# A change to a kernel

A Trainium2 kernel in Tile. Each change is traced through the code before it is run; then its result is given, and at the end why.

## The inputs

From the reference program:

~~~python
D_MODEL = 1024
BATCH = 1
SEQ = 512
DEPTH = 2
SC_WIDTH = D_MODEL // 2
SC_KERNEL = 3
MLA_HEADS = 8
MLA_NOPE = 64
MLA_ROPE = 32
MLA_V = 64
MLA_Q_RANK = 384
MLA_KV_RANK = 256
ROPE_BASE = 10000.0
Q_BLOCK = 128
IN_COLS = 3 * SC_WIDTH + MLA_Q_RANK + MLA_KV_RANK + MLA_ROPE
MIX_WIDTH = SC_WIDTH + MLA_HEADS * MLA_V
CONF_KERNEL = 31
CONF_WIDTH = D_MODEL
D_FF = 4 * D_MODEL
N_EVEN = (DEPTH + 1) // 2
N_ODD = DEPTH // 2
EPS = 1e-6
kernel_name = "hybrid_shortconv_mla_conformer_encoder"
_drawn_inputs = setup_inputs
def setup_inputs(seed: int = 0) -> dict:
    key = jax.random.key(seed)
    ks = jax.random.split(key, 24)
    def nrm(k, shape, fan_in):
        return jax.random.normal(k, shape, jnp.float32) * (fan_in ** -0.5)
    def gain(k, shape):
        return 1.0 + 0.05 * jax.random.normal(k, shape, jnp.float32)
    def bias(k, shape):
        return 0.02 * jax.random.normal(k, shape, jnp.float32)
    x = jax.random.normal(ks[0], (BATCH, SEQ, D_MODEL), jnp.float32)
    offsets = jax.random.randint(ks[1], (BATCH, 1), 0, SEQ, dtype=jnp.int32)
    positions = jnp.arange(SEQ, dtype=jnp.int32)[None, :] + offsets
    return {
        "x": x,
        "positions": positions,
        "sandwich_gains": gain(ks[2], (DEPTH, 4, D_MODEL)),
        "even_w_in": nrm(ks[3], (N_EVEN, D_MODEL, IN_COLS), D_MODEL),
        "even_sc_kernel": nrm(ks[4], (N_EVEN, SC_KERNEL, SC_WIDTH), SC_KERNEL),
        "even_q_norm": gain(ks[5], (N_EVEN, MLA_Q_RANK)),
        "even_w_uq": nrm(ks[6], (N_EVEN, MLA_Q_RANK, MLA_HEADS * (MLA_NOPE + MLA_ROPE)), MLA_Q_RANK),
        "even_kv_norm": gain(ks[7], (N_EVEN, MLA_KV_RANK)),
        "even_w_ukv": nrm(ks[8], (N_EVEN, MLA_KV_RANK, MLA_HEADS * (MLA_NOPE + MLA_V)), MLA_KV_RANK),
        "even_w_out": nrm(ks[9], (N_EVEN, MIX_WIDTH, D_MODEL), MIX_WIDTH),
        "odd_w_pw1": nrm(ks[10], (N_ODD, D_MODEL, 2 * CONF_WIDTH), D_MODEL),
        "odd_b_pw1": bias(ks[11], (N_ODD, 2 * CONF_WIDTH)),
        "odd_w_dw": nrm(ks[12], (N_ODD, CONF_KERNEL, CONF_WIDTH), CONF_KERNEL),
        "odd_b_dw": bias(ks[13], (N_ODD, CONF_WIDTH)),
        "odd_ln_g": gain(ks[14], (N_ODD, CONF_WIDTH)),
        "odd_ln_b": bias(ks[15], (N_ODD, CONF_WIDTH)),
        "odd_w_pw2": nrm(ks[16], (N_ODD, CONF_WIDTH, D_MODEL), CONF_WIDTH),
        "odd_b_pw2": bias(ks[17], (N_ODD, D_MODEL)),
        "mlp_w1": nrm(ks[18], (DEPTH, D_MODEL, D_FF), D_MODEL),
        "mlp_w2": nrm(ks[19], (DEPTH, D_FF, D_MODEL), D_FF),
    }
def setup_inputs(seed=0):
    import zlib
    import numpy as np
    out = dict(_drawn_inputs(seed))
    spreads = {}
    factors = {'even_q_norm': 8.0,
     'even_kv_norm': 8.0,
     'odd_b_pw1': 5.112,
     'odd_b_dw': 2.779,
     'odd_ln_b': 5.453,
     'odd_b_pw2': 3.38}
    for name, (base, spread) in spreads.items():
        noise = np.random.default_rng([zlib.crc32(name.encode()), seed]).standard_normal(out[name].shape)
        drawn = base * np.exp(spread * noise) if base else spread * noise
        out[name] = __import__('jax').numpy.asarray(drawn.astype(out[name].dtype))
    for name, factor in factors.items():
        out[name] = (out[name] * factor).astype(out[name].dtype)
    return out
~~~

## The kernel

This version passes the check below. Parts that the changes do not touch are left out, as marked.

~~~python
from contextlib import ExitStack
import numpy as np
import concourse.bass as bass
import concourse.tile as tile
from concourse import mybir
from concourse._compat import with_exitstack
F32 = mybir.dt.float32
F32R = mybir.dt.float32r
I32 = mybir.dt.int32
AF = mybir.ActivationFunctionType
ALU = mybir.AluOpType
AX = mybir.AxisListType
P = 128
T = 512
D = 1024
NC = D // P
NB = T // P
H = 8
NOPE = 64
ROPE = 32
EPS = 1e-6
SCALE = float((NOPE + ROPE) ** -0.5)
CK = 31
HALO = CK // 2
UW = T + 2 * HALO + 2
# ... lines 26 to 33 stand in the diff
TWO_PI = 2.0 * np.pi
C1 = 6.28125
C2 = float(np.float32(np.round((TWO_PI - C1) * 2.0**21) / 2.0**21))
C3 = float(np.float32(TWO_PI - C1 - C2))
PI_DOWN = 3.1415925
V_GAIN = 0
V_QN = V_GAIN + 64
V_KVN = V_QN + 3
V_SC = V_KVN + 2
V_BPW1 = V_SC + 12
V_BDW = V_BPW1 + 16
V_LNG = V_BDW + 8
V_LNB = V_LNG + 8
V_BPW2 = V_LNB + 8
V_DW = V_BPW2 + 8
NV = V_DW + 8 * CK
K_ID = 0
K_SEL = 128
K_ONE = 256
K_FREQ = 257
K_HALF = 258
K_A = 259
K_B = 260
K_C = 261
NK = 262
class Seg:
# ... lines 60 to 72 stand in the diff
    def __getitem__(self, s):
        return self.t[:, s.start - self.lo : s.stop - self.lo]
@with_exitstack
def trunk(ctx: ExitStack, tc: tile.TileContext, a, out: bass.AP):
    nc = tc.nc
    cp = ctx.enter_context(tc.tile_pool(name="cp", bufs=1))
    wp = ctx.enter_context(tc.tile_pool(name="wp", bufs=1))
    ap = ctx.enter_context(tc.tile_pool(name="ap", bufs=1))
    sp = ctx.enter_context(tc.tile_pool(name="sp", bufs=1))
    pp = ctx.enter_context(tc.tile_pool(name="pp", bufs=1, space=bass.MemoryType.PSUM))
    uid = [0]
    scope = {}
    def new(pool, tag, bufs, w=T, dt=F32):
        uid[0] += 1
# ... lines 87 to 97 stand in the diff
        return new(pp, tag, BANKS[tag])
    def accum():
        scope["turn"] += 1
        return ps(scope["acc"][scope["turn"] % len(scope["acc"])])
    def misc():
        return ps("mi")
# ... lines 104 to 116 stand in the diff
    sel = kst[:, K_SEL : K_SEL + P]
    one = kst[:, K_ONE : K_ONE + 1]
    def col(i, n=1):
# ... lines 120 to 131 stand in the diff
        hi = new(pool, pre + "hi", bufs, STRIP, F32R)[:, :n]
# ... lines 133 to 144 stand in the diff
                out=lo, in0=src, scalar=scale, in1=hi.bitcast(F32), op0=ALU.mult, op1=ALU.subtract
            )
    def mm(acc, terms):
        n = len(terms)
        for i, ((sh, sl), (mh, ml)) in enumerate(terms):
# ... lines 150 to 173 stand in the diff
                self.parts.append(t)
# ... lines 175 to 189 stand in the diff
                    nc.tensor.matmul(
                        s[:bw, b : b + 1],
                        q[:, b * bw : (b + 1) * bw],
                        one,
                        start=i == 0,
                        stop=i == len(self.parts) - 1,
                    )
# ... lines 197 to 202 stand in the diff
        )
        nc.vector.tensor_scalar(
            out=r.bitcast(I32), in0=v.bitcast(I32), scalar1=-0.5, scalar2=float(0x5F3759DF),
            op0=ALU.mult, op1=ALU.add,
        )
        for _ in range(3):
            nc.vector.scalar_tensor_tensor(
                out=q, in0=r, scalar=-0.5, in1=r, op0=ALU.mult, op1=ALU.mult
            )
            nc.vector.tensor_tensor(out=q, in0=q, in1=v, op=ALU.mult)
# ... lines 213 to 218 stand in the diff
        for b, sl in seg.blocks():
            nc.tensor.matmul(
                o[:, sl],
                r[:, b : b + 1].to_broadcast([bw, P]),
                ident[:bw, :bw],
                start=True,
                stop=True,
            )
        return o[:, seg.sl]
# ... lines 228 to 252 stand in the diff
    G = 4
    def w1_strip(layer, g, m, **kw):
        return strip(a["w1"][layer, g * NC + m], **kw)
    def w2_strip(layer, g, m, **kw):
        return strip(a["w2"][layer, g, m], **kw)
    def up(w, hs, dst, seg):
# ... lines 259 to 267 stand in the diff
        if first:
# ... lines 269 to 281 stand in the diff
                for seg in HALVES:
                    for m in range(NC):
                        up(ws[m], hs, hid[m], seg)
            else:
                for m in range(NC):
                    up(w1_strip(layer, g, m), hs, hid[m], FULL)
# ... lines 288 to 299 stand in the diff
        ycat=("ycat", 4 * NB, T), sqf=("ycat", 4 * NB, T), acc1f=("ycat", 4 * NB, T),
        pt=("pt", 4, 2 * T), pr=("pr", 4, T + 2), tq=("tq", 1, T),
    )
    warm = small(1)
    nc.vector.memset(warm, 0.0)
    nc.scalar.activation(warm, warm, AF.Copy)
    nc.sync.dma_start(vec[:, :V_QN], a["vecs"][:, :V_QN])
    xs = [Win(xt()) for _ in range(NC)]
# ... lines 308 to 314 stand in the diff
        for j in chunks:
            split_x(j)
    nc.sync.dma_start(kst, a["consts"])
    nc.sync.dma_start(vec[:, V_QN:], a["vecs"][:, V_QN:])
# ... lines 319 to 324 stand in the diff
    nc.vector.tensor_copy(ang, posi)
    nc.vector.tensor_scalar(
        out=ang, in0=ang, scalar1=kst[:, K_FREQ : K_FREQ + 1], scalar2=None, op0=ALU.mult
    )
    nc.vector.tensor_scalar(
        out=kk, in0=ang, scalar1=float(1.0 / TWO_PI), scalar2=MAGIC, op0=ALU.mult, op1=ALU.add
    )
    nc.vector.tensor_scalar(out=kk, in0=kk, scalar1=-MAGIC, scalar2=None, op0=ALU.add)
    for c in (C1, C2, C3):
        nc.vector.scalar_tensor_tensor(
            out=ang, in0=kk, scalar=-c, in1=ang, op0=ALU.mult, op1=ALU.add
        )
    nc.vector.tensor_scalar(
        out=ang, in0=ang, scalar1=-PI_DOWN, scalar2=PI_DOWN, op0=ALU.max, op1=ALU.min
    )
    nc.scalar.activation(kk, ang, AF.Sin, scale=kst[:, K_HALF : K_HALF + 1])
    nc.vector.tensor_scalar(
        out=z,
        in0=kk,
        scalar1=kst[:, K_A : K_A + 1],
        scalar2=kst[:, K_B : K_B + 1],
        op0=ALU.mult,
        op1=ALU.add,
    )
    nc.vector.tensor_tensor(out=z, in0=z, in1=kk, op=ALU.mult)
    nc.vector.tensor_scalar(
        out=z, in0=z, scalar1=kst[:, K_C : K_C + 1], scalar2=None, op0=ALU.add
    )
    def spread_sb(r):
        t = xt()
        nc.scalar.activation(t, spread(r), AF.Copy)
        return t
    R0 = spread_sb(rstd(s0.done(), D))
    def latent(m0, n, gain, slot):
        lat, ss = [], Sum(n, FULL)
        for j in range(n):
            acc = linear(win[m0 + j] if m0 + j < len(win) else strip(a["win"][m0 + j]), hs)
# ... lines 362 to 367 stand in the diff
        return lat, rstd(ss.done(), n * P)
    ql, rq_c = latent(0, 3, V_QN, lambda: Win(new(ap, "x", NC, dt=F32R)))
    kvl, rkv_c = latent(3, 2, V_KVN, lambda: Win(mt(F32R)))
    acc = linear(strip(a["win"][5]), hs)
    tk, zr = tmp("ycat"), tmp("ycat")
    nc.vector.tensor_tensor(out=zr, in0=z, in1=R0, op=ALU.mult)
    nc.vector.tensor_tensor(out=tk, in0=acc, in1=zr, op=ALU.mult)
    kpe = misc()
    nc.tensor.matmul(kpe, sel, tk, start=True, stop=True)
    K = [(mt(F32R), mt(F32R)), (mt(F32R), mt(F32R))]
    for par in range(2):
        pr = slice(64 - 64 * par, 128 - 64 * par)
        split((K[par][0][pr, :], K[par][1][pr, :]), kpe[pr, :], nc.vector)
    def ypair():
        return Win(tmp("ycat", F32R)), Win(tmp("ycat", F32R))
    ya = []
    for i in range(4):
        accc = linear(strip(a["win"][6 + 3 * i]), hs)
        tcg = tmp("pr")[:, :T]
        nc.vector.tensor_tensor(out=tcg, in0=accc, in1=R0, op=ALU.mult)
        accx = linear(strip(a["win"][7 + 3 * i]), hs)
        cx = tmp("pr")
        nc.gpsimd.memset(cx[:, 0:1], 0.0)
        nc.gpsimd.memset(cx[:, T + 1 : T + 2], 0.0)
        tx = tmp("tq")
        nc.vector.tensor_tensor(out=tx, in0=accx, in1=R0, op=ALU.mult)
        nc.gpsimd.tensor_tensor(out=cx[:, 1 : T + 1], in0=tx, in1=tcg, op=ALU.mult)
        v = tmp("pr")[:, :T]
        nc.vector.tensor_scalar(
            out=v, in0=cx[:, 0:T], scalar1=col(V_SC + i * 3), scalar2=None, op0=ALU.mult
        )
        for k in (1, 2):
            nc.vector.scalar_tensor_tensor(
                out=v,
                in0=cx[:, k : k + T],
                scalar=col(V_SC + i * 3 + k),
                in1=v,
                op0=ALU.mult,
                op1=ALU.add,
            )
        accb = linear(strip(a["win"][8 + 3 * i]), hs)
        tb = tmp("pr")[:, :T]
        nc.vector.tensor_tensor(out=tb, in0=accb, in1=R0, op=ALU.mult)
        nc.gpsimd.tensor_tensor(out=v, in0=v, in1=tb, op=ALU.mult)
        h = ypair()
        split((h[0].t, h[1].t), v, nc.gpsimd)
        ya.append(h)
    rq = spread(rq_c)
    TE, TO = ht(), ht()
    nc.scalar.activation(TE[0:64, :], rq[0:64, :], AF.Copy)
    nc.scalar.activation(TO[64:128, :], rq[64:128, :], AF.Copy)
    nc.vector.tensor_tensor(out=TE[64:128, :], in0=rq[64:128, :], in1=z[64:128, :], op=ALU.mult)
    nc.vector.tensor_tensor(out=TO[0:64, :], in0=rq[0:64, :], in1=z[0:64, :], op=ALU.mult)
    rkv = spread_sb(rkv_c)
    wv = strip(a["wv"])
    V = []
    for b in range(NB):
        acc = ps("S")
        mm(
            acc,
            [
                (
                    tuple(t.t[:, b * P : (b + 1) * P] for t in kvl[k]),
                    tuple(t[:, k * T : (k + 1) * T] for t in wv),
# ... lines 432 to 435 left out
        h = ht(F32R), ht(F32R)
        split(h, acc, nc.vector, rkv_c[:, b : b + 1])
        V.append(h)
    Qs = [(ht(F32R), ht(F32R)) for _ in range(2)]
    yb = []
    for p in range(H // 2):
        acc = linear(strip(a["wk"][p]), kvl, acc=ps("pj"))
        tkn = ht()
        nc.vector.tensor_tensor(out=tkn, in0=acc, in1=rkv, op=ALU.mult)
        yt = ypair()
        for par in range(2):
            h = 2 * p + par
            nr = slice(64 * par, 64 * par + 64)
            Kh, Q = K[par], Qs[par]
            split((Kh[0][nr, :], Kh[1][nr, :]), tkn[nr, :], nc.vector if p == 0 else nc.gpsimd)
            acc = linear(strip(a["wq"][h]), ql, acc=ps("pj"))
            tq = tmp("tq")
            nc.vector.tensor_tensor(out=tq, in0=acc, in1=(TE, TO)[par], op=ALU.mult)
            split(Q, tq, nc.vector if h == 0 else nc.gpsimd)
            for seg in HALVES:
                PT = [tmp("pt", F32R).rearrange("p (k q) -> p k q", k=NB) for _ in range(2)]
                for b in range(seg.lo // P, seg.hi // P):
                    S = ps("S")
                    mm(S, [(tuple(t[:, b * P : (b + 1) * P] for t in Q), Kh)])
                    mx, sm = small(1), small(1)
                    nc.vector.reduce_max(out=mx, in_=S, axis=AX.X)
                    nc.vector.tensor_scalar(
                        out=mx, in0=mx, scalar1=-SCALE, scalar2=None, op0=ALU.mult
                    )
                    pr_ = tmp("pr")[:, :T]
                    nc.scalar.activation(pr_, S, AF.Exp, bias=mx, scale=SCALE, accum_out=sm)
                    nc.vector.reciprocal(sm, sm)
                    nc.vector.tensor_scalar(
                        out=pr_, in0=pr_, scalar1=sm, scalar2=None, op0=ALU.mult
                    )
                    tp = misc()
                    for kb in range(NB):
                        nc.tensor.transpose(
                            tp[:, kb * P : (kb + 1) * P], pr_[:, kb * P : (kb + 1) * P], ident
                        )
                    o = b * P - seg.lo
                    dst = tuple(t[:, :, o : o + P] for t in PT)
                    split(dst, tp.rearrange("p (k q) -> p k q", k=NB), nc.vector)
                o = ps("o")[:, seg.sl]
                mm(
                    o,
                    [
                        (
                            tuple(t[:, p * P : (p + 1) * P] for t in V[kb]),
                            tuple(t[:, kb, :] for t in PT),
                        )
                        for kb in range(NB)
                    ],
                )
                split((yt[0].t[nr, seg.sl], yt[1].t[nr, seg.sl]), o[nr, :], nc.vector)
        yb.append(yt)
    ycat = ya + yb
    ws = [strip(a["wout"][m]) for m in range(NC)]
    ms = [Win(mt()) for _ in range(NC)]
    xs = [Win(xt()) for _ in range(NC)]
    for j in range(NC):
        load_x(xs[j], j)
    hs = [hpair() for _ in range(NC)]
    for seg in HALVES:
        ssum = Sum(NC, seg)
        for m in range(NC):
# ... lines 502 to 527 stand in the diff
            nc.gpsimd.memset(u[:, 0:HALO], 0.0)
            nc.gpsimd.memset(u[:, HALO + T : UW], 0.0)
        nc.vector.scalar_tensor_tensor(
            out=u[:, HALO + seg.lo : HALO + seg.hi],
            in0=acca,
            scalar=col(V_BPW1 + c),
            in1=tg,
# ... lines 535 to 652 stand in the diff
    return np.ascontiguousarray(
        w.reshape(k // P, P, m // P, P).transpose(2, 1, 0, 3).reshape(m // P, P, k)
    )
def _cols(v):
    return np.ascontiguousarray(v.reshape(-1, P).T)
def _consts():
    half = ROPE // 2
    inv = (1.0 / np.power(np.float32(10000.0), np.arange(half, dtype=np.float32) / half)).astype(np.float32)
    k = np.zeros((P, NK), np.float32)
    k[:, K_ID : K_ID + P] = np.eye(P)
    for m in range(P):
        j, base = m % 32, (m // 64) * 64
        k[base + j, K_SEL + m] = 1.0
        k[base + 32 + j, K_SEL + m] = 1.0
    k[:, K_ONE] = 1.0
    for p in range(P):
        j, s = p % 32, (p // 32) % 2
        k[p, K_FREQ] = inv[j % half]
        if s == 0:
            k[p, K_HALF], k[p, K_A], k[p, K_B], k[p, K_C] = 0.5, -2.0, 0.0, 1.0
        else:
            k[p, K_HALF], k[p, K_A], k[p, K_B], k[p, K_C] = 1.0, 0.0, (-1.0 if j < half else 1.0), 0.0
    return k
def _pack(i):
    i = {n: np.asarray(v) for n, v in i.items()}
    half = ROPE // 2
    swap = np.r_[half:ROPE, 0:half]
    win = i["even_w_in"][0]
    b, c, x = (win[:, n * 512 : (n + 1) * 512] for n in range(3))
    lat = win[:, 1536:2176]
    kr = win[:, 2176:2208]
    kr2 = np.concatenate([kr, kr[:, swap]], axis=1)
    parts = [lat, kr2, kr2]
    for n in range(4):
        s = slice(n * P, (n + 1) * P)
        parts += [c[:, s], x[:, s], b[:, s]]
# ... lines 689 to 695 left out
    wk = np.ascontiguousarray(ukv[:, :, :NOPE].reshape(256, 512))
    wv = ukv[:, :, NOPE:].reshape(2, P, 512).transpose(1, 0, 2).reshape(P, 1024)
    dw = i["odd_w_dw"][0]
    vecs = [
        _cols(i["sandwich_gains"]),
        _cols(i["even_q_norm"]),
        _cols(i["even_kv_norm"]),
        i["even_sc_kernel"][0].reshape(3, 4, P).transpose(2, 1, 0).reshape(P, 12),
        _cols(i["odd_b_pw1"]),
        _cols(i["odd_b_dw"]),
        _cols(i["odd_ln_g"]),
        _cols(i["odd_ln_b"]),
        _cols(i["odd_b_pw2"]),
        dw.reshape(CK, NC, P).transpose(2, 1, 0).reshape(P, NC * CK),
    ]
    w2 = i["mlp_w2"].reshape(2, 4, D, D)
    return {
        "xT": np.ascontiguousarray(i["x"][0].T),
        "positions": np.ascontiguousarray(i["positions"]),
        "consts": _consts(),
        "vecs": np.ascontiguousarray(np.concatenate(vecs, axis=1)),
        "win": _blocks(np.concatenate(parts, axis=1)),
        "wq": _blocks(np.concatenate(heads, axis=1)),
        "wk": _blocks(wk),
        "wv": np.ascontiguousarray(wv),
        "wout": _blocks(i["even_w_out"][0]),
        "pw1": _blocks(i["odd_w_pw1"][0]),
        "pw2": _blocks(i["odd_w_pw2"][0]),
        "w1": np.stack([_blocks(i["mlp_w1"][n]) for n in range(2)]),
        "w2": np.stack([np.stack([_blocks(w2[n, g]) for g in range(4)]) for n in range(2)]),
    }
def kernel(**inputs):
    import concourse.bacc as bacc
    from concourse.bass_utils import run_bass_kernel_spmd
    nc = bacc.Bacc("TRN2", target_bir_lowering=False, num_devices=1)
    arrays, args = {}, {}
    for name, v in _pack(inputs).items():
        arrays[f"in_{name}"] = v
        args[name] = nc.dram_tensor(
# ... lines 735 to 741 stand in the diff
~~~

## The check

Each version is built for the chip and then run in the instruction-level simulator with its race detector on. The run must end, and the outputs must be finite and agree with the reference within bounds. A version can fail by a data race, a semaphore race, a deadlock, NaN or inf, wrong values, a read of memory that it has not written, or a refusal by the build. The simulator fills memory that was never written with NaN and refuses most reads of bytes that still belong to an earlier tile. Tile gives a tile its slot at its first write; tiles of one tag take their slots in the order in which the code first writes them, while other ready work may be reordered; a deadlock over slots is found when the kernel is built. The race detector takes semaphore waits and drains, with what follows from them, as order. Queue order serves between TensorE's matmuls and transposes, except in the row-tile case below; on another engine it does not order a compute instruction's write after an earlier compute instruction's read, whatever the distance. It also counts as data races, when nothing orders them, two engines on one PSUM bank and 32-partition quadrant, reads included; two matmuls from different row tiles of one tiling mode into one bank and quadrant; and two Pool instructions in which different Q7 cores both read or both write the same 16 partitions, the cores being counted from each operand's start partition. A wait on an engine's compute instruction covers its earlier compute instructions. Most reads of SBUF or PSUM bytes last written under another tensor's name are refused, padding included.

## Change 1, to the kernel above

~~~diff
--- before.py
+++ after.py
@@ -26,8 +26,23 @@
 STRIP = 1024
 N_W = 8
 N_RAW = 2
-CONV = [("pe", 0, 31), ("v", 1, 0, 240, 3), ("v", 2, 0, 240, 3), ("v", 1, 240, 512, 3), ("v", 2, 240, 512, 3), ("out", 0), ("pe", 3, 31), ("v", 4, 0, 512, 6), ("v", 5, 0, 512, 6), ("out", 3), ("pe", 7, 10), ("v", 6, 0, 256, 6), ("out", 7), ("v", 7, 0, 256, 4)]
-CONV_B = [("v", 6, 256, 512, 6), ("v", 7, 256, 512, 4)]
+FIRST = 1
+NEXT = 3
+PROGRAM = [('up', 'A', 0, 1), ('down', 'A', 0, 1), ('up', 'A', 0, 2), ('down', 'A', 0, 2), ('up', 'A', 0, 3), ('down', 'A', 0, 3), ('join0', 'A'), ('up', 'B', 0, 1), ('pw1', 'A', 0, 8), ('down', 'B', 0, 1), ('up', 'B', 0, 2), ('down', 'B', 0, 2), ('up', 'B', 0, 3), ('norm', 'A'), ('down', 'B', 0, 3), ('join0', 'B'), ('pw2', 'A'), ('pw1', 'B', 0, 3), ('join', 'A'), ('pw1', 'B', 3, 8), ('up', 'A', 1, 0), ('down', 'A', 1, 0), ('up', 'A', 1, 1), ('down', 'A', 1, 1), ('up', 'A', 1, 2), ('norm', 'B'), ('pw2', 'B'), ('join', 'B'), ('down', 'A', 1, 2), ('up', 'B', 1, 0), ('down', 'B', 1, 0), ('up', 'B', 1, 1), ('down', 'B', 1, 1), ('up', 'B', 1, 2), ('down', 'B', 1, 2)]
+LO = {('up', 'A', 0, 1): (2, 1), ('down', 'A', 0, 1): (2, 1), ('up', 'A', 0, 2): (2, 1), ('down', 'A', 0, 2): (2, 1), ('up', 'A', 0, 3): (2, 1), ('down', 'A', 0, 3): (2, 1)}
+CONV_A = [(0, 0)] * 8
+CONV_B = [(0, 0)] * 8
+TAP_US = 0.4
+GAP = 0.8
+PULL = (0, 1, 2, 0, 1)
+PULL_N = (0, 2, 1)
+FILL = {"up": 2.2, "down": 2.2, "first": 2.5, "sum": 1.9, "pw1": 4.7, "pw2": 2.2}
+DIAG_ACT = True
+AHEAD = 3
+RAW0 = 8
+MINW = 256
+HW = 272
+PAD = 16
 CHAIN = {"sq": 3, "acc1": 2, "t": 2, "t2": 2}
 BANKS = {"S": 3, "pj": 2, "o": 1, "mi": 2}
 MAGIC = 12582912.0
@@ -60,13 +75,15 @@
     def __init__(self, lo, hi, bw):
         self.lo, self.hi, self.bw = lo, hi, bw
         self.w, self.nb = hi - lo, (hi - lo) // bw
+        self.n = max(self.w, MINW)
     @property
     def sl(self):
         return slice(self.lo, self.hi)
     def blocks(self):
         return [(b, slice(self.lo + b * self.bw, self.lo + (b + 1) * self.bw)) for b in range(self.nb)]
 FULL = Seg(0, T, P)
-HALVES = (Seg(0, 256, P), Seg(256, T, P))
+HALVES = A, B = Seg(0, 256, P), Seg(256, T, P)
+A1, B1 = Seg(0, 272, 68), Seg(272, T, 120)
 class Win:
     def __init__(self, t, lo=0):
         self.t, self.lo = t, lo
@@ -87,11 +104,11 @@
         return pool.tile([P, w], dt, tag=tag, bufs=bufs, name=f"{tag}{uid[0]}")
     def phase(name, acc, **tags):
         pool = tc.tile_pool(name=name, bufs=1, reuse_waits="tile")
-        scope.update(sb=pool.__enter__(), tags=tags, acc=acc, turn=0, raws=0, sum=nc.vector)
+        scope.update(sb=pool.__enter__(), tags=tags, acc=acc, turn=0, raws=0, los=0, lo=(1, 0), sum=nc.vector, square=nc.vector)
         return pool
     def tmp(kind, dt=F32):
         if kind in CHAIN:
-            return new(ap, kind, CHAIN[kind], 256, dt)
+            return new(ap, kind, CHAIN[kind], HW, dt)
         tag, bufs, w = scope["tags"][kind]
         return new(scope["sb"], tag, bufs, w, dt)
     def ps(tag):
@@ -104,13 +121,13 @@
     def xt():
         return new(ap, "x", NC)
     def ht(dt=F32):
-        return new(ap, "h", 2 * NC, dt=dt)
+        return new(ap, "h", 2 * NC, T + PAD, dt=dt)[:, :T]
     def mt(dt=F32):
         return new(ap, "m", NC, dt=dt)
     def hpair():
-        return Win(ht(F32R)), Win(ht(F32R))
+        return tuple(Win(new(ap, "h", 2 * NC, T + PAD, dt=F32R)) for _ in range(2))
     def small(w=NB):
-        return new(sp, f"s{w}", 16, w)
+        return new(sp, f"s{w}", 8 if w == 1 else 12, w)
     kst = cp.tile([P, NK], F32, name="kst")
     vec = cp.tile([P, NV], F32, name="vec")
     ident = kst[:, K_ID : K_ID + P]
@@ -120,12 +137,12 @@
         return vec[:, i : i + n]
     def load_x(t, j):
         nc.sync.dma_start(t.t, a["xT"][j * P : (j + 1) * P, :])
-    def strip(src, eng=None, pool=None, extra=None):
+    def strip(src, pool=None, extra=None):
         n = src.shape[-1]
         pool, pre, bufs = (wp, "w", N_W) if extra is None else (scope["sb"], "e", extra)
         scope["raws"] += 1
         more = scope["tags"].get("raw")
-        if more and scope["raws"] % (N_RAW + more[1]) < more[1]:
+        if more and scope["raws"] > RAW0 and scope["raws"] % (N_RAW + more[1]) < more[1]:
             raw = tmp("raw")[:, :n]
         else:
             raw = new(wp, "raw", N_RAW, STRIP)[:, :n]
@@ -133,12 +150,18 @@
         lo = new(pool, pre + "lo", bufs, STRIP, F32R)[:, :n]
         nc.sync.dma_start(raw, src)
         nc.scalar.activation(hi, raw, AF.Copy)
-        (eng or nc.gpsimd).tensor_tensor(out=lo, in0=raw, in1=hi.bitcast(F32), op=ALU.subtract)
+        scope["los"] += 1
+        eng = nc.vector if scope["los"] % scope["lo"][0] < scope["lo"][1] else nc.gpsimd
+        eng.tensor_tensor(out=lo, in0=raw, in1=hi.bitcast(F32), op=ALU.subtract)
         return hi, lo
-    def split(dst, src, eng, scale=None):
+    def split(dst, src, eng, scale=None, late=None):
         hi, lo = dst
         nc.scalar.activation(hi, src, AF.Copy, scale=1.0 if scale is None else scale)
-        if scale is None:
+        if late is not None:
+            late.append(
+                lambda: eng.tensor_tensor(out=lo, in0=src, in1=hi.bitcast(F32), op=ALU.subtract)
+            )
+        elif scale is None:
             eng.tensor_tensor(out=lo, in0=src, in1=hi.bitcast(F32), op=ALU.subtract)
         else:
             nc.vector.scalar_tensor_tensor(
@@ -150,24 +173,49 @@
             nc.tensor.matmul(acc, sh, mh, start=i == 0, stop=False)
             nc.tensor.matmul(acc, sh, ml, start=False, stop=False)
             nc.tensor.matmul(acc, sl, mh, start=False, stop=i == n - 1)
-    def linear(w, xs, seg=FULL, acc=None):
-        acc = (accum() if acc is None else acc)[:, seg.sl]
+    def linear(w, xs, seg=FULL, acc=None, back=False):
+        lo = seg.hi - seg.n if back else seg.lo
+        cols = slice(lo, lo + seg.n)
+        acc = (accum() if acc is None else acc)[:, : seg.n]
         wh, wl = w
         mm(
             acc,
             [
                 (
                     (wh[:, k * P : k * P + P], wl[:, k * P : k * P + P]),
-                    (x[0][seg.sl], x[1][seg.sl]),
+                    (x[0][cols], x[1][cols]),
                 )
                 for k, x in enumerate(xs)
             ],
         )
-        return acc
+        return acc[:, seg.lo - lo : seg.hi - lo]
+    late, convs, credit, turn = [], [], [0.0], [0]
+    def settle(keep=0):
+        while len(late) > keep:
+            late.pop(0)()
+    def fill(us):
+        if scope.get("pulling"):
+            return
+        credit[0] += us
+        while convs and credit[0] >= TAP_US:
+            credit[0] -= TAP_US
+            turn[0] += 1
+            conv = convs[turn[0] % min(len(convs), 2)]
+            if next(conv, None) is None:
+                convs.remove(conv)
+        if not convs:
+            credit[0] = min(credit[0], 0.0)
+    steps = []
+    def pull(n):
+        scope["pulling"] = True
+        while n and steps and not steps[0][0]:
+            steps.pop(0)[1]()
+            n -= 1
+        scope["pulling"] = False
     class Sum:
         def __init__(self, n, seg, eng=None):
             self.n, self.seg, self.eng = n, seg, eng or scope["sum"]
-            self.parts, self.i, self.own = [], 0, False
+            self.parts, self.i, self.n_sq, self.own = [], 0, 0, False
         def add(self, t, own=False):
             self.i += 1
             if self.i == 1 or self.i == self.n:
@@ -175,15 +223,17 @@
                 self.own = own
             else:
                 acc = self.parts[0]
-                dst = acc if self.own else tmp("acc1" if self.seg.w <= 256 else "acc1f")[:, : self.seg.w]
+                dst = acc if self.own else tmp("acc1" if self.seg.w <= HW else "acc1f")[:, : self.seg.w]
                 self.eng.tensor_tensor(out=dst, in0=acc, in1=t, op=ALU.add)
                 self.parts[0], self.own = dst, True
         def square(self, src):
-            first = self.i == 0 and self.n > 1
-            t = tmp(("acc1" if first else "sq") + ("" if self.seg.w <= 256 else "f"))[:, : self.seg.w]
+            first = self.n_sq == 0 and self.n > 1
+            self.n_sq += 1
+            t = tmp(("acc1" if first else "sq") + ("" if self.seg.w <= HW else "f"))[:, : self.seg.w]
             nc.scalar.activation(t, src, AF.Square)
-            self.add(t, first)
+            late.append(lambda: self.add(t, first))
         def done(self):
+            settle()
             s, bw = misc(), self.seg.bw
             for b in range(self.seg.nb):
                 for i, q in enumerate(self.parts):
@@ -197,6 +247,7 @@
             return s[:bw, : self.seg.nb]
     def rstd(s, d):
         bw, nb = s.shape
+        fill(GAP)
         v, r, q = (small()[:bw, :nb] for _ in range(3))
         nc.vector.tensor_scalar(
             out=v, in0=s, scalar1=1.0 / d, scalar2=EPS, op0=ALU.mult, op1=ALU.add
@@ -213,6 +264,7 @@
             nc.vector.scalar_tensor_tensor(
                 out=r, in0=q, scalar=1.5, in1=r, op0=ALU.add, op1=ALU.mult
             )
+        fill(GAP)
         return r
     def spread(r, seg=FULL):
         o, bw = misc(), seg.bw
@@ -228,25 +280,38 @@
     def gains(layer, n):
         return V_GAIN + (layer * 4 + n) * NC
     def residual(xs, ms, s, gain, seg):
+        pull(PULL[0])
         bc = spread(rstd(s, D), seg)
+        pull(PULL[1])
+        def add(j, t):
+            nc.vector.scalar_tensor_tensor(
+                out=xs[j][seg.sl], in0=t, scalar=col(gain + j), in1=xs[j][seg.sl],
+                op0=ALU.mult, op1=ALU.add,
+            )
         for j in range(NC):
             t = tmp("t")[:, : seg.w]
             nc.vector.tensor_tensor(out=t, in0=ms[j][seg.sl], in1=bc, op=ALU.mult)
-            nc.vector.scalar_tensor_tensor(
-                out=xs[j][seg.sl], in0=t, scalar=col(gain + j), in1=xs[j][seg.sl],
-                op0=ALU.mult, op1=ALU.add,
-            )
+            settle()
+            late.append(lambda j=j, t=t: add(j, t))
+        settle()
     def prenorm(xs, gain, hs, seg):
         s = Sum(NC, seg)
+        pull(PULL[2])
         for j in range(NC):
             s.square(xs[j][seg.sl])
-        bc = spread(rstd(s.done(), D), seg)
+            settle(1)
+        s = s.done()
+        pull(PULL[3])
+        bc = spread(rstd(s, D), seg)
+        pull(PULL[4])
         for j in range(NC):
             t = tmp("t2")[:, : seg.w]
             nc.vector.scalar_tensor_tensor(
                 out=t, in0=xs[j][seg.sl], scalar=col(gain + j), in1=bc, op0=ALU.mult, op1=ALU.mult
             )
-            split((hs[j][0][seg.sl], hs[j][1][seg.sl]), t, nc.vector)
+            settle()
+            split((hs[j][0][seg.sl], hs[j][1][seg.sl]), t, nc.vector, late=late)
+        settle()
     def boundary(layer, n, ssum, seg, ms, hs):
         residual(xs, ms, ssum.done(), gains(layer, n), seg)
         prenorm(xs, gains(layer, 2) if n == 1 else gains(layer + 1, 0), hs, seg)
@@ -259,9 +324,12 @@
         acc = linear(w, hs, seg)
         y = tmp("y")[:, : seg.w]
         nc.scalar.activation(y, acc, AF.Relu)
-        nc.vector.scalar_tensor_tensor(
-            out=y, in0=acc, scalar=0.0, in1=y, op0=ALU.max, op1=ALU.mult
-        )
+        if scope["square"] is nc.scalar:
+            nc.scalar.activation(y, y, AF.Square)
+        else:
+            nc.vector.scalar_tensor_tensor(
+                out=y, in0=acc, scalar=0.0, in1=y, op0=ALU.max, op1=ALU.mult
+            )
         split((dst[0][seg.sl], dst[1][seg.sl]), y, nc.vector)
     def down(w, hid, m, seg, first, ssum=None):
         acc = linear(w, hid, seg)
@@ -269,13 +337,14 @@
             nc.scalar.activation(m[seg.sl], acc, AF.Copy)
         else:
             nc.vector.tensor_tensor(out=m[seg.sl], in0=acc, in1=m[seg.sl], op=ALU.add)
+        settle()
         if ssum is not None:
             ssum.square(m[seg.sl])
     MLP = dict(acc=["S", "pj", "S", "pj", "S", "o"], hid=("hid", 2 * NC, T), y=("y", 3, T))
-    def hids():
-        return [(Win(tmp("hid", F32R)), Win(tmp("hid", F32R))) for _ in range(NC)]
-    def mlp(layer, hs, ms, post):
-        for g in range(G):
+    def hids(lo=0):
+        return [(Win(tmp("hid", F32R), lo), Win(tmp("hid", F32R), lo)) for _ in range(NC)]
+    def mlp(layer, groups, hs, ms, post=None):
+        for g in groups:
             hid = hids()
             if g == 0:
                 ws = [w1_strip(layer, g, m) for m in range(NC)]
@@ -288,12 +357,19 @@
             if g < G - 1:
                 for m in range(NC):
                     down(w2_strip(layer, g, m), hid, ms[m], FULL, g == 0)
-        ws = [w2_strip(layer, G - 1, m, extra=2 if m < 2 else None) for m in range(NC)]
-        for seg in HALVES:
-            ssum = Sum(NC, seg)
-            for m in range(NC):
-                down(ws[m], hid, ms[m], seg, False, ssum)
-            post(ssum, seg)
+            else:
+                ws = [w2_strip(layer, g, m, extra=2 if m < 2 else None) for m in range(NC)]
+                for seg in HALVES:
+                    ssum = Sum(NC, seg)
+                    for m in range(NC):
+                        down(ws[m], hid, ms[m], seg, False, ssum)
+                    post(ssum, seg)
+    queue, ahead = [], []
+    def take():
+        while queue and len(ahead) <= AHEAD:
+            src, scope["lo"] = queue.pop(0)
+            ahead.append(strip(src))
+        return ahead.pop(0)
     ph = phase(
         "m0",
         acc=["S", "pj", "S", "pj", "S"],
@@ -308,7 +384,7 @@
     hs = [hpair() for _ in range(NC)]
     def split_x(j):
         load_x(xs[j], j)
-        split((hs[j][0].t, hs[j][1].t), xs[j].t, nc.vector, col(gains(0, 0) + j))
+        split((hs[j][0].t[:, :T], hs[j][1].t[:, :T]), xs[j].t, nc.vector, col(gains(0, 0) + j))
     win = []
     for chunks in ((0, 1), (2, 3, 4), (5, 6, 7)):
         win.append(strip(a["win"][len(win)]))
@@ -319,6 +395,7 @@
     s0 = Sum(NC, FULL, nc.vector)
     for j in range(NC):
         s0.square(xs[j].t)
+        settle()
     posi = tmp("ycat", I32)
     nc.scalar.dma_start(posi, a["positions"].to_broadcast([P, T]))
     ang, kk, z = tmp("ycat"), tmp("ycat"), xt()
@@ -362,6 +439,7 @@
             t = tmp("ycat")
             nc.vector.tensor_tensor(out=t, in0=acc, in1=R0, op=ALU.mult)
             ss.square(t)
+            settle()
             h = slot(), slot()
             split((h[0].t, h[1].t), t, nc.vector, col(gain + j))
             lat.append(h)
@@ -502,26 +580,30 @@
             down(ws[m], ycat, ms[m], seg, True, ssum)
         boundary(0, 1, ssum, seg, ms, hs)
     ph.__exit__(None, None, None)
+    tp = ctx.enter_context(tc.tile_pool(name="tp", bufs=1, reuse_waits="tile"))
     ph = phase("m1", **MLP)
-    ms = [Win(mt()) for _ in range(NC)]
-    hs2 = [hpair() for _ in range(NC)]
-    mlp(0, hs, ms, lambda ssum, seg: boundary(0, 3, ssum, seg, ms, hs2))
-    hs = hs2
+    for h in hs:
+        for t in h:
+            nc.scalar.activation(t[T : T + PAD], ident[:, :PAD], AF.Copy, scale=0.0)
+    mlp(0, range(FIRST - 1), hs, ms)
+    taps = vec[:, V_DW : V_DW + NC * CK]
+    taps_hi, taps_lo = tmp("y", F32R)[:, : NC * CK], new(tp, "taps", 1, NC * CK)
+    split((taps_hi, taps_lo), taps, nc.vector)
+    mlp(0, range(FIRST - 1, FIRST), hs, ms)
     ph.__exit__(None, None, None)
     ph = phase(
         "m2",
-        acc=["S"],
-        u=("u", NC, UW), us=("us", 2, UW), sg=("sg", 2, UW), prod=("prod", 4, UW),
-        pacc=("pacc", 2, UW), raw=("raw2", 3, STRIP), dg=("dg", 12, P), wr=("wr", 1, NC * CK),
+        acc=["S", "pj", "S", "pj", "S", "o"],
+        u=("u", NC, UW), prod=("prod", 3, 256), us=("us", 2, 256 + 2 * HALO), dg=("dg", 12, P),
+        hid=("hid", 2 * NC, HW), y=("y", 3, HW), sg=("y", 3, HW),
+        raw=("raw2", 1, STRIP),
     )
-    taps = vec[:, V_DW : V_DW + NC * CK]
-    taps_hi, taps_lo = tmp("wr", F32R), cp.tile([P, NC * CK], F32, name="taps_lo")
-    split((taps_hi, taps_lo), taps, nc.vector)
+    scope["square"] = nc.scalar
     us = [tmp("u") for _ in range(NC)]
     def glu(c, wa, wg, seg):
         u = us[c]
-        acca = linear(wa, hs, seg)
-        accg = linear(wg, hs, seg)
+        acca = linear(wa, hs, seg, back=True)
+        accg = linear(wg, hs, seg, back=True)
         tg = tmp("sg")[:, : seg.w]
         nc.scalar.activation(tg, accg, AF.Sigmoid, bias=col(V_BPW1 + NC + c))
         if seg.lo == 0:
@@ -535,118 +617,161 @@
             op0=ALU.add,
             op1=ALU.mult,
         )
-    ws = [(strip(a["pw1"][c]), strip(a["pw1"][NC + c])) for c in range(4)]
-    for seg in HALVES:
-        for c in range(4):
-            glu(c, *ws[c], seg)
-    for c in range(4, NC):
-        glu(c, strip(a["pw1"][c]), strip(a["pw1"][NC + c]), FULL)
-    def conv_pe(c, n):
-        cv = ps("o")
-        uh, ul = tmp("us", F32R), tmp("us", F32R)
-        split((uh, ul), us[c], nc.vector)
-        terms = []
-        for k in range(n):
-            i = c * CK + k
-            dh, dl = tmp("dg", F32R), tmp("dg", F32R)
-            nc.scalar.activation(dh, ident, AF.Copy, scale=col(V_DW + i))
+    vs, todo, normed = [m.t for m in ms], [], []
+    def convolve(c, seg, n_pe, n_pool):
+        acc = vs[c][:, seg.sl]
+        def tap(k):
+            return us[c][:, seg.lo + k : seg.hi + k], col(V_DW + c * CK + k)
+        if n_pe:
+            w = seg.w + 2 * HALO
+            uh, ul = tmp("us", F32R)[:, :w], tmp("us", F32R)[:, :w]
+            split((uh, ul), us[c][:, seg.lo : seg.lo + w], nc.vector)
+            terms = []
+            for k in range(n_pe):
+                i = c * CK + k
+                dh, dl = tmp("dg", F32R), tmp("dg", F32R)
+                nc.scalar.activation(dh, ident, AF.Copy, scale=col(V_DW + i))
+                diag_lo(dl, taps_lo[:, i : i + 1])
+                terms.append(((dh, dl), (uh[:, k : k + seg.w], ul[:, k : k + seg.w])))
+            cv = accum()[:, : seg.w]
+            mm(cv, terms)
+            nc.scalar.activation(acc, cv, AF.Identity, bias=col(V_BDW + c))
+        else:
+            src, wk = tap(0)
+            nc.scalar.activation(acc, src, AF.Identity, scale=wk, bias=col(V_BDW + c))
+        k0 = max(n_pe, 1)
+        for k in range(k0, k0 + n_pool):
+            src, wk = tap(k)
+            t = tmp("prod")[:, : seg.w]
+            nc.scalar.activation(t, src, AF.Copy, scale=wk)
+            nc.gpsimd.tensor_tensor(out=acc, in0=acc, in1=t, op=ALU.add)
+        def steps():
+            for k in range(k0 + n_pool, CK):
+                src, wk = tap(k)
+                nc.vector.scalar_tensor_tensor(
+                    out=acc, in0=src, scalar=wk, in1=acc, op0=ALU.mult, op1=ALU.add
+                )
+                yield k
+        convs.append(steps())
+    def diag_lo(dl, t):
+        if DIAG_ACT:
+            nc.scalar.activation(dl, ident, AF.Copy, scale=t)
+        else:
             nc.gpsimd.tensor_scalar(
-                out=dl, in0=ident, scalar1=taps_lo[:, i : i + 1], scalar2=0.0,
-                op0=ALU.mult, op1=ALU.add,
-            )
-            terms.append(((dh, dl), (uh[:, k : k + T], ul[:, k : k + T])))
-        mm(cv, terms)
-        return cv, n
-    def conv_out(c, cv, n):
-        acc = vs[c] if n == CK else tmp("pacc")[:, :T]
-        nc.scalar.activation(acc, cv, AF.Identity, bias=col(V_BDW + c))
-        return acc, n
-    def conv(c, lo, hi, n_pool, acc=None, k0=0):
-        def tap(k):
-            return us[c][:, lo + k : hi + k], col(V_DW + c * CK + k)
-        cv = ps("pj")[:, : hi - lo]
-        if acc is not None:
-            acc = acc[:, lo:hi]
-        ks = list(range(k0, CK))
-        for k in ks[:n_pool]:
-            src, wk = tap(k)
-            if acc is None:
-                acc = tmp("pacc")[:, : hi - lo]
-                nc.scalar.activation(acc, src, AF.Identity, scale=wk, bias=col(V_BDW + c))
-            else:
-                t = tmp("prod")[:, : hi - lo]
-                nc.scalar.activation(t, src, AF.Copy, scale=wk)
-                nc.gpsimd.tensor_tensor(out=acc, in0=acc, in1=t, op=ALU.add)
-        for i, k in enumerate(ks[n_pool:]):
-            src, wk = tap(k)
-            if i == 0:
-                nc.vector.tensor_scalar(out=cv, in0=src, scalar1=wk, scalar2=None, op0=ALU.mult)
-            else:
-                nc.vector.scalar_tensor_tensor(
-                    out=cv, in0=src, scalar=wk, in1=cv, op0=ALU.mult, op1=ALU.add
-                )
-        nc.vector.tensor_tensor(out=vs[c][:, lo:hi], in0=cv, in1=acc, op=ALU.add)
-    vs = [mt() for _ in range(NC)]
-    on_pe = {}
-    def convolve(steps):
-        for step, c, *args in steps:
-            if step == "pe":
-                on_pe[c] = conv_pe(c, *args)
-            elif step == "out":
-                on_pe[c] = conv_out(c, *on_pe[c])
-            else:
-                conv(c, *args, *on_pe.get(c, ()))
-    ms = [Win(tmp(kind)[:, :T]) for kind in ["us", "us", "sg", "sg"] + ["prod"] * 4]
-    hs2 = [hpair() for _ in range(NC)]
-    ws = [strip(a["pw2"][m]) for m in range(NC)]
-    def layer_norm(seg, slot):
-        sl = []
+                out=dl, in0=ident, scalar1=t, scalar2=0.0, op0=ALU.mult, op1=ALU.add
+            )
+    def layer_norm(seg):
         vsum = Sum(NC, seg, nc.gpsimd)
         for c in range(NC):
             vsum.add(vs[c][:, seg.sl])
         mu = small()[: seg.bw, : seg.nb]
+        fill(GAP)
         nc.vector.tensor_scalar(
             out=mu, in0=vsum.done(), scalar1=1.0 / D, scalar2=None, op0=ALU.mult
         )
         mub = spread(mu, seg)
+        fill(GAP)
+        pull(PULL_N[0])
         s2 = Sum(NC, seg)
         for c in range(NC):
             v = vs[c][:, seg.sl]
             nc.vector.tensor_tensor(out=v, in0=v, in1=mub, op=ALU.subtract)
+            settle()
             s2.square(v)
-        rb = spread(rstd(s2.done(), D), seg)
+        s2 = s2.done()
+        pull(PULL_N[1])
+        rb = spread(rstd(s2, D), seg)
+        pull(PULL_N[2])
         for c in range(NC):
             v = vs[c][:, seg.sl]
             nc.vector.tensor_tensor(out=v, in0=v, in1=rb, op=ALU.mult)
+            settle(1)
             nc.scalar.activation(v, v, AF.Silu, bias=col(V_LNB + c), scale=col(V_LNG + c))
-            t = slot()
-            sl.append((Win(t[:, 0 : seg.w], seg.lo), Win(t[:, seg.w : 2 * seg.w], seg.lo)))
-            split((sl[c][0][seg.sl], sl[c][1][seg.sl]), v, nc.vector)
-        return sl
-    def pw2(seg, sl):
-        ssum = Sum(NC, seg)
-        for m in range(NC):
-            acc = linear(ws[m], sl, seg)
-            nc.scalar.activation(ms[m][seg.sl], acc, AF.Identity, bias=col(V_BPW2 + m))
-            ssum.square(ms[m][seg.sl])
-        return ssum
-    A, B = HALVES
-    convolve(CONV)
-    sl_a = layer_norm(A, lambda: ht(F32R))
-    convolve(CONV_B)
-    scope["acc"] = ["S", "pj", "S", "pj", "S", "o"]
-    sum_a = pw2(A, sl_a)
-    sl_b = layer_norm(B, lambda: tmp("u", F32R))
-    boundary(1, 1, sum_a, A, ms, hs2)
-    boundary(1, 1, pw2(B, sl_b), B, ms, hs2)
+            split((hs[c][0][seg.sl], hs[c][1][seg.sl]), v, nc.vector, late=late)
+        settle()
+    def start(c, seg):
+        if (CONV_A if seg is A1 else CONV_B)[c][0]:
+            return
+        if seg is A1:
+            convolve(c, A, *CONV_A[c])
+        else:
+            todo.append((c, B, *CONV_B[c]))
+            if normed:
+                convolve(*todo.pop(0))
+    half0, half1 = {"A": A1, "B": B1}, {"A": A, "B": B}
+    hid, sums = {}, {}
+    def up_step(h, layer, g, m):
+        seg = (half1 if layer else half0)[h]
+        if m == 0:
+            hid[h] = hids(seg.lo)
+        up(take(), hs, hid[h][m], seg)
+        fill(FILL["up"])
+    def down_step(h, layer, g, m):
+        seg = (half1 if layer else half0)[h]
+        last = layer == 0 and g == G - 1
+        if last and m == 0:
+            sums[h] = Sum(NC, seg)
+        down(take(), hid[h], ms[m], seg, g == 0, sums[h] if last else None)
+        fill(FILL["sum" if last else "down" if g else "first"])
+    def pw1_step(h, c):
+        glu(c, take(), take(), half0[h])
+        start(c, half0[h])
+        fill(FILL["pw1"])
+    def pw2_step(h, m):
+        seg = half1[h]
+        if m == 0:
+            sums[h] = Sum(NC, seg)
+        acc = linear(take(), hs, seg)
+        nc.scalar.activation(ms[m][seg.sl], acc, AF.Identity, bias=col(V_BPW2 + m))
+        settle()
+        sums[h].square(ms[m][seg.sl])
+        fill(FILL["pw2"])
+    def norm_step(h):
+        while convs:
+            fill(1.0)
+        if h == "A":
+            normed.append(h)
+            while todo:
+                convolve(*todo.pop(0))
+        layer_norm(half1[h])
+    for what, h, *args in PROGRAM:
+        lo = LO.get((what, h, *args), (1, 0))
+        def add(fn, *fargs, chain=False):
+            steps.append((chain, lambda: fn(*fargs)))
+        if what == "up":
+            queue.extend((a["w1"][args[0], args[1] * NC + m], lo) for m in range(NC))
+            for m in range(NC):
+                add(up_step, h, *args, m)
+        elif what == "down":
+            queue.extend((a["w2"][args[0], args[1], m], lo) for m in range(NC))
+            for m in range(NC):
+                add(down_step, h, *args, m)
+        elif what == "pw1":
+            queue.extend((a["pw1"][i], lo) for c in range(*args) for i in (c, NC + c))
+            for c in range(*args):
+                add(pw1_step, h, c)
+        elif what == "conv":
+            add(lambda h, c: convolve(c, half1[h], *(CONV_A if h == "A" else CONV_B)[c]), h, *args)
+        elif what == "norm":
+            add(norm_step, h, chain=True)
+        elif what == "pw2":
+            queue.extend((a["pw2"][m], lo) for m in range(NC))
+            for m in range(NC):
+                add(pw2_step, h, m)
+        elif what == "join0":
+            add(lambda h: boundary(0, 3, sums[h], half0[h], ms, hs), h, chain=True)
+        elif what == "join":
+            add(lambda h: boundary(1, 1, sums[h], half1[h], ms, hs), h, chain=True)
+    with tc.manual_schedule(engines={mybir.EngineType.DVE}):
+        while steps:
+            steps.pop(0)[1]()
     ph.__exit__(None, None, None)
     ph = phase("m3", **MLP)
-    ms2 = [Win(mt()) for _ in range(NC)]
     def finish(ssum, seg):
-        residual(xs, ms2, ssum.done(), gains(1, 3), seg)
+        residual(xs, ms, ssum.done(), gains(1, 3), seg)
         for j in range(NC):
             nc.sync.dma_start(out[j * P : (j + 1) * P, seg.sl], xs[j][seg.sl])
-    mlp(1, hs2, ms2, finish)
+    mlp(1, range(NEXT, G), hs, ms, finish)
     ph.__exit__(None, None, None)
 def _blocks(w):
     k, m = w.shape
@@ -735,7 +860,7 @@
             f"in_{name}", v.shape, mybir.dt.from_np(v.dtype), kind="ExternalInput"
         ).ap()
     out = nc.dram_tensor("out_0", (D, T), F32, kind="ExternalOutput").ap()
-    with tile.TileContext(nc) as tc:
+    with tile.TileContext(nc, schedule_with_timeline_sim=True) as tc:
         trunk(tc, args, out)
     r = run_bass_kernel_spmd(nc, [arrays], core_ids=[0])
     return np.ascontiguousarray(r.results[0]["out_0"].T)[None]
~~~

### Trace

1. Hunks in order:
- Constants: PROGRAM, LO, fill and pull tables, HW=272, PAD=16, MINW=256; CONV_A and CONV_B become zeros.
- Seg gains `n`; new A1=(0,272,68) and B1=(272,512,120).
- CHAIN tiles widen to 272. Tag "h" widens to 528 columns. `small` gets 8 and 12 bufs.
- `strip` picks its low-part engine from `scope["lo"]`. `split` can defer its second half into `late`.
- `linear` reads `seg.n` columns and returns a slice of its PSUM tile; `back` moves the window left.
- Sum, rstd, residual and prenorm gain settle, fill and pull.
- `up` may square on ScalarE; `down` settles; `hids(lo)`; `mlp` takes groups; `take` feeds strips.
- m0: settle calls. m1: pads of hs written, taps split into "y" and pool tp. m2: new tags, step program, manual DVE order. m3: last group only.
- The TileContext takes a new argument.

2. Space in m0, in bytes per partition, rounded to 32. cp: 1056+1536=2592. wp: 65536+8192=73728. ap: x 16384, h 16·2112=33792, m 16384, chain 9·1088=9792, together 76352. sp: 256+384=640. Base 153312. m0 adds ycat 32768, pt 16384, pr 4·2080=8320, tq 2048, which is 59520. The sum is 212832 against about 208 KiB, as the Trainium skill's "SBUF — State Buffer" gives for use. It fits.

3. Space in the later phases. With taps (992) the base is 154304. m1 has 32768+6144=38912. m2: u 17408, prod 3072, us 2·1152=2304, dg 6144, hid 17408, y 3264, raw 4096, giving 53696, total 208000. m3: 38912 plus "e" 16384, total 209600. All fit.

4. Segment arithmetic. A1: 272/68=4 blocks, w=272, n=272. B1: 240/120=2 blocks, w=240, n=max(240,256)=256. A and B: n=256. FULL: n=512. One matmul's output is at most 512 fp32 columns, so it stays in one bank. The rstd tiles have 4 columns, enough for 4 blocks.

5. Does `linear` over B1 read past the written part of hs? `lo=272`, `cols=slice(272, 528)`. The "h" tile is 528 wide, and m1 writes the last sixteen columns: `nc.scalar.activation(t[T : T + PAD], ident[:, :PAD], AF.Copy, scale=0.0)`, for both halves of each pair, before `mlp(0, range(FIRST - 1), ...)`. hs is not reallocated afterwards, and prenorm writes only inside 0:512. The reads of hs in `up` are covered.

6. `glu` uses `back=True`. For B1, lo=512-256=256, so columns 256:512 are read and `acc[:, 16:256]` returned. Columns 256:272 come from A1's join0. norm A and join A write half1 A, which is 0:256, so 256:272 still holds data under the same name. The extra columns are discarded. For A1, lo=0. This closes.

7. The other input of `linear` in m2 is `hid`. Tag: `hid=("hid", 2 * NC, HW)`, sixteen slots of 272 columns. `up_step`, h="B", layer 0: `hid[h] = hids(seg.lo)`, so each Win has lo=272. `up` takes `y = tmp("y")[:, : seg.w]`, 240 columns, then `split((dst[0][seg.sl], dst[1][seg.sl]), y, nc.vector)`. `seg.sl` is 272:512, and `self.t[:, s.start - self.lo : s.stop - self.lo]` gives t[:, 0:240]. So each of the sixteen B tiles has 0:240 written, high and low alike.

8. Who reads them? `down_step` calls `down(take(), hid[h], ms[m], seg, ...)`, and `down` begins `acc = linear(w, hid, seg)` with `back` False. Then lo=272, cols=272:528, and the Win gives t[:, 0:256]. mm streams `x[0][cols]` and `x[1][cols]` at k=0, a middle k=4 and k=7, each 256 wide. Columns 240:256 are read. Does any line write them? m1's pad loop runs over `for h in hs` only; `hids` only constructs; `up` stops at 240. No printed line writes 240:256 of a B hid tile.

9. What bytes are there? m2's first user of the tag is ('up','A',0,1): sixteen tiles, each written over 0:272 since A1.w=272. Groups 2 and 3 of A take the same sixteen slots again. ('up','B',0,1) takes them next, so 240:256 was last written under an A tile's name. The values would be finite and `return acc[:, 0:240]` drops their output, but the matmul still reads them. The check refuses most reads of bytes last written under another tensor's name. This is met at the first matmul of ('down','B',0,1), m=0.

10. Is it schedule dependent? The slots rotate among exactly sixteen tiles, and the missing write exists nowhere, so no order supplies it. In layer 1, B has lo=256, w=n=256, and `up` writes t[:, 0:256]; that case is sound. A1 is sound too, since n=w.

11. Could the build stop earlier? DVE is kept in program order. `late` closures settle inside each down, residual and prenorm. acc1 has 2 slots: during join0 A the B sum is not started, because pulls total four steps of ('up','B',0,1) at most. In norm A, pulled steps of ('down','B',0,3) open one acc1 after `s2.done()`, and the A tile is then only awaiting its matmul. No cycle appears.

12. hid reuse: `up B 0 1` starts only after `down A 0 3` has been issued, because join0 A follows it and pulls only later steps. `take` keeps at most four strips ahead against eight "w" slots, and pw1 takes two. This gives no slot cycle.

13. Operands: `taps_hi` is 248 of 512 columns of a "y" tile and is read only while making taps_lo; taps_lo lives in tp, which outlives m2. With both CONV lists (0, 0), `n_pe` is 0, so the diagonals are never made. The first tap writes vs over the segment before the DVE taps add to it. The conv for A reads us to column 285, while `start` returns only if `[0]` is nonzero, so it runs: `convolve(c, A, ...)` reads us 0:286, and glu A1 wrote 0:287 with the left pad. B reads 256:542, queued in todo until norm A, and its first write of vs[256:512] comes after that.

14. In that last item order matters: `normed` is filled at norm A, when ms columns 272:512 still await ('down','B',0,3) and join0 B. But todo is filled only by pw1 B, which follows join0 B in PROGRAM, so todo is empty at norm A. This closes.

15. Weighing: the certain fault is the read of sixteen unwritten columns in B's hid tiles at the first layer 0 down of B. A builder deadlock in the manual order remains possible but nothing on the page shows one. The forecast is a refused read of another tile's bytes in the simulator.

Verdict before the run: it reads memory that it has not written, or goes out of bounds (chance of passing: 7 in 100).

### Result

The version read memory that it had not written, or went out of bounds.

~~~text
RuntimeError: Attempt to read data for sbuf tensor hid1035_5510 (id: 823) accessed memory that's potentially conflicting with
  - hid935_4901 (line 104, id: 741)
~~~

## Trying a fix

Steps 8 and 9 found it: `hid1035_5510` is the B tile read, `hid935_4901` the older tag "hid" tile. `up` must fill all `seg.n` columns. Also, `norm_step` for B pulls three `pw2_step` calls before their `hs` exists; `pw2` B must be chained.

~~~diff
--- before.py
+++ after.py
@@ -705,5 +705,5 @@
         if m == 0:
             hid[h] = hids(seg.lo)
-        up(take(), hs, hid[h][m], seg)
+        up(take(), hs, hid[h][m], Seg(seg.lo, seg.lo + seg.n, seg.bw))
         fill(FILL["up"])
     def down_step(h, layer, g, m):
@@ -758,5 +758,5 @@
             queue.extend((a["pw2"][m], lo) for m in range(NC))
             for m in range(NC):
-                add(pw2_step, h, m)
+                add(pw2_step, h, m, chain=h == "B")
         elif what == "join0":
             add(lambda h: boundary(0, 3, sums[h], half0[h], ms, hs), h, chain=True)
~~~

For B1 the wider segment is 272:528, so `up` writes 0:256 of both hid halves; the last sixteen columns come from the zero pads of `hs`. The y and hid tiles hold 272 columns, so no space is added. Chaining B's pw2 steps keeps them behind the norm, and only removes pulls. The first run stopped early, so a later race or wrong value that it hid remains the main risk. Chance of passing: 77 in 100.

The patched version passed the check.

The pass confirms the two hunks together; neither was run alone, and the patched version was not run on a chip. The first cures the read by writing its columns. The second gives up norm B's pulls; in `PROGRAM`, moving `('up', 'A', 1, 2)` behind `('norm', 'B')` would keep work there. "before their `hs` exists" is loose to falsehood: those columns exist, with old contents. Neither "must" holds: padding `hid` would also serve for the first, and that move, which puts eight steps in front of the three pulls, for the second (the padding was not run).

## Why change 1 failed

The check decides the first fault: it refuses most reads of bytes last written under another tensor's name, this matmul's among them, even where the result is dropped. Before the change `linear` read `x[0][seg.sl]`, the same columns that `up` wrote.

A second fault, by the code, is one of program order: Tile orders conflicting accesses as the code issues them, so a step pulled ahead of the writes it needs reads the old data. Until its count is spent, `pull` stops only at a chained step or an empty list, and the `pw2` B steps were not chained. The earlier kernel called `layer_norm` before `pw2` for each half.

On a chip the first read alone would likely do no harm (not run): each moving column yields its own output column, and `acc[:, seg.lo - lo : seg.hi - lo]` drops the extra ones. The early `pw2` steps would give wrong values there too.

The trace in hindsight. The forecast was right, by the right cause; steps 7 to 9 decided it. Step 13 is false where it says B is "queued in todo until norm A": `pw1` B follows `norm` A, so `normed` is already filled and `start` convolves at once; step 14 has `todo` empty at `norm` A. The sums of steps 2 and 3 recount, but step 3 overstates m2: with `n_pe` and `n_pool` zero no tile of `prod`, `us` or `dg` is made, so m2 needs 11520 bytes less. The first run reached the simulator, and a deadlock over slots is found at build, so step 15's doubt about a builder deadlock is settled: there was none.

The trace missed a second defect, which no run shows alone. In `PROGRAM`, `('pw2', 'B')` follows `('norm', 'B')`, so `pull(PULL_N[1])` and `pull(PULL_N[2])` would issue three `pw2` B steps before that half of `hs` is rewritten. They also overwrite columns of `ms`, the tiles that `vs` still normalises.

To carry over. When a segment's matmul is widened past its own width, compare the columns written under the tile's name with the columns each consumer streams, for every operand, even where the extra output columns are discarded. Padding the one tensor that is visibly short (`hs`) does not cover the intermediate tile. Where steps can be pulled forward, check which step follows each pull, whether its inputs are already written and whether the data that it overwrites is still to be read.
